# Second-layer head pipeline: which engine clears the query padding and the block-diagonal sample weights, with the slot waits around it

A Trainium2 kernel in Tile, reviewed for correctness before it was run.

## The reference

~~~python
import jax, jax.numpy as jnp
from jax import lax
import numpy as np
D_MODEL = 2048
BATCH = 1
SEQ = 256
DEPTH = 2
DEC_BATCH = 1
DEC_SEQ = 32
PAST_LEN = 128
CHUNK = 64
N_MIXERS = 2
N_A_LAYERS = (DEPTH + 1) // 2
N_B_LAYERS = DEPTH // 2
EXPAND = 2
GM_WIDTH = EXPAND * D_MODEL
GM_BLOCK = 128
GM_GROUPS = 16
GM_GROUP_DIM = GM_WIDTH // GM_GROUPS
SB_HEADS = 16
SB_HEAD_DIM = D_MODEL // SB_HEADS
SB_WIDTH = SB_HEADS * SB_HEAD_DIM
SB_Q_BLOCK = 128
NORM_EPS = 1e-6
LN_EPS = 1e-5
kernel_name = "stickbreak_gmlp_hybrid_stream_step"
def rms_norm(x, g):
    xf = x.astype(jnp.float32)
    y = xf * lax.rsqrt(jnp.mean(xf * xf, axis=-1, keepdims=True) + NORM_EPS)
    return (y * g.astype(jnp.float32)).astype(x.dtype)
def layer_norm(x, g, b):
    xf = x.astype(jnp.float32)
    mu = jnp.mean(xf, axis=-1, keepdims=True)
    xc = xf - mu
    var = jnp.mean(xc * xc, axis=-1, keepdims=True)
    y = xc * lax.rsqrt(var + LN_EPS) * g.astype(jnp.float32) + b.astype(jnp.float32)
    return y.astype(x.dtype)
def chunk_causal_mask(n):
    pos = jnp.arange(n)
    return (pos[None, :] // CHUNK) <= (pos[:, None] // CHUNK)
def gmlp_branch(h, w_in, ln_g, ln_b, w_s, b_s, w_out):
    bsz, seq_len, _ = h.shape
    blk = min(seq_len, GM_BLOCK)
    n_blk = seq_len // blk
    proj = jnp.einsum('bld,de->ble', h, w_in)
    u, v, z = jnp.split(proj, 3, axis=-1)
    u = jax.nn.gelu(u)
    v = layer_norm(jax.nn.gelu(v), ln_g, ln_b)
    w = w_s[:, :blk, :blk] * chunk_causal_mask(blk).astype(w_s.dtype)
    vb = v.reshape(bsz, n_blk, blk, GM_GROUPS, GM_GROUP_DIM)
    mixed = jnp.einsum('gts,bnsgc->bntgc', w, vb) + b_s[:, :blk].T[None, None, :, :, None]
    s = u * mixed.reshape(bsz, seq_len, GM_WIDTH)
    y = s * jax.nn.silu(z)
    return jnp.einsum('ble,ed->bld', y, w_out), v
def stick_breaking_attend(q, k, v, q_offset):
    tq = q.shape[1]
    scale = SB_HEAD_DIM ** -0.5
    outs = []
    for start in range(0, tq, SB_Q_BLOCK):
        stop = min(start + SB_Q_BLOCK, tq)
        n_keys = q_offset + stop
        qb = q[:, start:stop].astype(jnp.float32)
        kb = k[:, :n_keys].astype(jnp.float32)
        vb = v[:, :n_keys].astype(jnp.float32)
        logits = jnp.einsum('bqhd,bkhd->bhqk', qb, kb) * scale
        t_pos = q_offset + jnp.arange(start, stop)
        s_pos = jnp.arange(n_keys)
        strict = s_pos[None, :] < t_pos[:, None]
        log_fail = jnp.where(strict, jax.nn.log_sigmoid(-logits), 0.0)
        later_fail = lax.cumsum(log_fail, axis=3, reverse=True) - log_fail
        weights = jnp.where(strict, jnp.exp(jax.nn.log_sigmoid(logits) + later_fail), 0.0)
        outs.append(jnp.einsum('bhqk,bkhd->bqhd', weights, vb))
    return jnp.concatenate(outs, axis=1).astype(v.dtype)
def sb_branch(h, w_in, w_out, cache_k, cache_v):
    bsz, seq_len, _ = h.shape
    proj = jnp.einsum('bld,de->ble', h, w_in)
    q, k, v, z = jnp.split(proj, 4, axis=-1)
    q = q.reshape(bsz, seq_len, SB_HEADS, SB_HEAD_DIM)
    k = k.reshape(bsz, seq_len, SB_HEADS, SB_HEAD_DIM)
    v = v.reshape(bsz, seq_len, SB_HEADS, SB_HEAD_DIM)
    if cache_k is None:
        o = stick_breaking_attend(q, k, v, 0)
    else:
        k_all = jnp.concatenate([cache_k.astype(k.dtype), k], axis=1)
        v_all = jnp.concatenate([cache_v.astype(v.dtype), v], axis=1)
        o = stick_breaking_attend(q, k_all, v_all, cache_k.shape[1])
    y = o.reshape(bsz, seq_len, SB_WIDTH) * jax.nn.silu(z)
    return jnp.einsum('ble,ed->bld', y, w_out), k, v
def setup_inputs(seed: int = 0) -> dict:
    key = jax.random.key(seed)
    ks = jax.random.split(key, 16)
    f32 = jnp.float32
    x_prompt = jax.random.normal(ks[0], (BATCH, SEQ, D_MODEL), f32)
    x_sample = jax.random.normal(ks[1], (DEC_BATCH, DEC_SEQ, D_MODEL), f32)
    cache_sb_k = jax.random.normal(ks[2], (N_B_LAYERS, DEC_BATCH, PAST_LEN, SB_HEADS, SB_HEAD_DIM), f32)
    cache_sb_v = jax.random.normal(ks[3], (N_B_LAYERS, DEC_BATCH, PAST_LEN, SB_HEADS, SB_HEAD_DIM), f32)
    norm_g = 1.0 + 0.02 * jax.random.normal(ks[4], (DEPTH, D_MODEL), f32)
    final_norm_g = 1.0 + 0.02 * jax.random.normal(ks[5], (D_MODEL,), f32)
    gm_w_in = jax.random.normal(ks[6], (N_A_LAYERS, D_MODEL, 3 * GM_WIDTH), f32) * D_MODEL ** -0.5
    gm_ln_g = 1.0 + 0.02 * jax.random.normal(ks[7], (N_A_LAYERS, GM_WIDTH), f32)
    gm_ln_b = 0.02 * jax.random.normal(ks[8], (N_A_LAYERS, GM_WIDTH), f32)
    gm_w_s = jax.random.normal(ks[9], (N_A_LAYERS, GM_GROUPS, GM_BLOCK, GM_BLOCK), f32) * GM_BLOCK ** -0.5
    gm_b_s = 1.0 + 0.02 * jax.random.normal(ks[10], (N_A_LAYERS, GM_GROUPS, GM_BLOCK), f32)
    gm_w_out = jax.random.normal(ks[11], (N_A_LAYERS, GM_WIDTH, D_MODEL), f32) * GM_WIDTH ** -0.5
    sb_w_in = jax.random.normal(ks[12], (N_B_LAYERS, D_MODEL, 4 * SB_WIDTH), f32) * D_MODEL ** -0.5
    sb_w_out = jax.random.normal(ks[13], (N_B_LAYERS, SB_WIDTH, D_MODEL), f32) * SB_WIDTH ** -0.5
    return {"x_prompt": x_prompt, "x_sample": x_sample, "cache_sb_k": cache_sb_k, "cache_sb_v": cache_sb_v,
            "norm_g": norm_g, "final_norm_g": final_norm_g,
            "gm_w_in": gm_w_in, "gm_ln_g": gm_ln_g, "gm_ln_b": gm_ln_b, "gm_w_s": gm_w_s, "gm_b_s": gm_b_s,
            "gm_w_out": gm_w_out, "sb_w_in": sb_w_in, "sb_w_out": sb_w_out}
def reference(x_prompt, x_sample, cache_sb_k, cache_sb_v, norm_g, final_norm_g,
              gm_w_in, gm_ln_g, gm_ln_b, gm_w_s, gm_b_s, gm_w_out, sb_w_in, sb_w_out):
    xp, xs = x_prompt, x_sample
    gm_v_rows = []
    kp_rows, vp_rows, ks_rows, vs_rows = [], [], [], []
    for i in range(DEPTH):
        hp = rms_norm(xp, norm_g[i])
        hs = rms_norm(xs, norm_g[i])
        j = i // N_MIXERS
        if i % N_MIXERS == 0:
            dp, _ = gmlp_branch(hp, gm_w_in[j], gm_ln_g[j], gm_ln_b[j], gm_w_s[j], gm_b_s[j], gm_w_out[j])
            ds, v_new = gmlp_branch(hs, gm_w_in[j], gm_ln_g[j], gm_ln_b[j], gm_w_s[j], gm_b_s[j], gm_w_out[j])
            gm_v_rows.append(v_new)
        else:
            dp, kp, vp = sb_branch(hp, sb_w_in[j], sb_w_out[j], None, None)
            ds, kn, vn = sb_branch(hs, sb_w_in[j], sb_w_out[j], cache_sb_k[j], cache_sb_v[j])
            kp_rows.append(kp)
            vp_rows.append(vp)
            ks_rows.append(kn)
            vs_rows.append(vn)
        xp = xp + dp
        xs = xs + ds
    y_prompt = rms_norm(xp, final_norm_g)
    y_sample = rms_norm(xs, final_norm_g)
    k_prompt_new = jnp.stack(kp_rows)
    v_prompt_new = jnp.stack(vp_rows)
    k_sample_new = jnp.stack(ks_rows)
    v_sample_new = jnp.stack(vs_rows)
    gm_v_sample = jnp.stack(gm_v_rows)
    return (y_prompt, y_sample, k_prompt_new, v_prompt_new, k_sample_new, v_sample_new, gm_v_sample)
_first_inputs = setup_inputs
def setup_inputs(seed=0):
    import zlib
    import numpy as np
    out = dict(_first_inputs(seed))
    spreads = {}
    factors = {}
    for name, (base, spread) in spreads.items():
        noise = np.random.default_rng([zlib.crc32(name.encode()), seed]).standard_normal(out[name].shape)
        drawn = base * np.exp(spread * noise) if base else spread * noise
        out[name] = __import__('jax').numpy.asarray(drawn.astype(out[name].dtype))
    for name, factor in factors.items():
        out[name] = (out[name] * factor).astype(out[name].dtype)
    return out
_narrow_inputs = setup_inputs
def setup_inputs(seed=0):
    out = dict(_narrow_inputs(seed))
    wider = {'final_norm_g': 3.08, 'gm_ln_g': 3.18, 'gm_ln_b': 3.19, 'gm_b_s': 8.16}
    for name, times in wider.items():
        mean = out[name].mean()
        out[name] = (mean + times * (out[name] - mean)).astype(out[name].dtype)
    return out
_drawn_inputs = setup_inputs
def setup_inputs(seed=0):
    import zlib
    import numpy as np
    out = dict(_drawn_inputs(seed))
    spreads = {}
    factors = {}
    for name, (base, spread) in spreads.items():
        noise = np.random.default_rng([zlib.crc32(name.encode()), seed]).standard_normal(out[name].shape)
        drawn = base * np.exp(spread * noise) if base else spread * noise
        out[name] = __import__('jax').numpy.asarray(drawn.astype(out[name].dtype))
    for name, factor in factors.items():
        out[name] = (out[name] * factor).astype(out[name].dtype)
    return out
~~~

## The kernel before

This version deadlocked:

~~~text
DeadlockException: Deadlock detected!
Tile cache_9833 (needed by I-9834, InstDMACopy from kernel.py::508) is waiting for a slot of tag 'cache' (without tag= or offset=, a tile's tag is its name) of pool 'tq' (bufs=2); all of that tag's slots are held by cache_9524, cache_9606.
Tile raw_9955 (needed by I-9956, InstDMACopy from kernel.py::76) is waiting for a slot of tag 'raw' (without tag= or offset=, a tile's tag is its name) of pool 'wr' (bufs=4); all of that tag's slots are held by raw_9803, raw_9842, raw_9872, raw_9925.
If the tiles on a line above must be live at the same time, raise bufs= for their tag or give some of them another tag.
  line 731, in kernel: with tile.TileContext(nc) as tc:
~~~

~~~python
from contextlib import ExitStack
import concourse.bass as bass
import concourse.tile as tile
from concourse import mybir
from concourse._compat import with_exitstack
from concourse.masks import make_identity
F32 = mybir.dt.float32
F32R = mybir.dt.float32r
AF = mybir.ActivationFunctionType
ALU = mybir.AluOpType
P = 128
D = 2048
T = 288
TP = 256
TS = 32
GW = 4096
NG = 16
NH = 16
PAST = 128
KD = D // P
HK = 8
NORM_EPS = 1e-6
LN_EPS = 1e-5
SCALE = float(P) ** -0.5
LG = 448
LA = 256
LB = 288
LC = 416
NEG = -1e30
LN_EXP = "natural_log_exp_and_others"
@with_exitstack
def encoder(ctx, tc, xT, gcols, win1, wout1, win2, wout2, lngb, ws, bs, cache, yT, kT_o, vT_o, gmv_o):
    nc = tc.nc
    PS = bass.MemoryType.PSUM
    const = ctx.enter_context(tc.tile_pool(name="const", bufs=1))
    hp = ctx.enter_context(tc.tile_pool(name="hp", bufs=KD))
    vp = ctx.enter_context(tc.tile_pool(name="vp", bufs=NG))
    wr = ctx.enter_context(tc.tile_pool(name="wr", bufs=4))
    wsp = ctx.enter_context(tc.tile_pool(name="wsp", bufs=6))
    ps_acc = ctx.enter_context(tc.tile_pool(name="ps_acc", bufs=3, space=PS))
    ps_t = ctx.enter_context(tc.tile_pool(name="ps_t", bufs=2, space=PS))
    ps_l = ctx.enter_context(tc.tile_pool(name="ps_l", bufs=2, space=PS))
    ps_o = ctx.enter_context(tc.tile_pool(name="ps_o", bufs=1, space=PS))
    V, A, G, PE, SP = nc.vector, nc.scalar, nc.gpsimd, nc.tensor, nc.sync
    halves = []
    def queue(ap, n=2):
        for i in range(n):
            halves.append(ap[:, i * HK * P:(i + 1) * HK * P])
    NCT = GW // P
    for c in range(NCT):
        queue(win1[NCT + c])
    for part in range(2):
        for c in range(16 * part, 16 * part + 16):
            queue(win1[c])
            queue(win1[2 * NCT + c])
        for m in range(KD):
            queue(wout1[part, m])
    order2 = []
    for h in range(NH):
        order2 += [("k", h), ("q", h), ("v", h)]
        if h:
            order2.append(("z", h - 1))
    order2.append(("z", NH - 1))
    col2 = {"q": 0, "k": NH, "v": 2 * NH, "z": 3 * NH}
    for nm, h in order2:
        queue(win2[col2[nm] + h])
    for m in range(KD):
        queue(wout2[m])
    raws, parts = {}, {}
    nxt = {"load": 0, "split": 0, "mm": 0}
    LOAD_AHEAD, SPLIT_AHEAD = 7, 4
    def load_to(j):
        while nxt["load"] <= min(j, len(halves) - 1):
            i = nxt["load"]
            t = wr.tile([P, HK * P], F32, tag="raw", name="raw")
            SP.dma_start(out=t, in_=halves[i])
            raws[i] = t
            nxt["load"] += 1
    def split_to(j):
        while nxt["split"] <= min(j, len(halves) - 1):
            i = nxt["split"]
            load_to(i)
            raw = raws.pop(i)
            hi = wsp.tile([P, HK, P], F32R, tag="whi", name="whi")
            lo = wsp.tile([P, HK, P], F32R, tag="wlo", name="wlo")
            r3 = raw.rearrange("p (k c) -> p k c", k=HK)
            A.activation(out=hi, in_=r3, func=AF.Copy)
            V.tensor_tensor(out=lo, in0=r3, in1=hi.bitcast(F32), op=ALU.subtract)
            parts[i] = (hi, lo)
            nxt["split"] += 1
    events = {}
    step = [0]
    def at(s, when, fn):
        events.setdefault((s, when), []).append(fn)
    def fire(when):
        for fn in events.pop((step[0], when), []):
            fn()
    def products(ps, rhs, k, w, kk, first, last):
        hi, lo = w
        x = rhs[k]
        PE.matmul(ps, hi[:, kk, :], x[:, 0, :], start=first, stop=False)
        PE.matmul(ps, hi[:, kk, :], x[:, 1, :], start=False, stop=False)
        PE.matmul(ps, lo[:, kk, :], x[:, 0, :], start=False, stop=last)
    six = [True]
    def bank():
        i = step[0] % 6 if six[0] else 0
        if i < 3:
            return ps_acc.tile([P, T], F32, tag="acc", name="acc")
        if i < 5:
            return ps_l.tile([P, T], F32, tag="lg", name="accl")
        return ps_o.tile([P, T], F32, tag="o", name="acco")
    def project(rhs, nhalf=2, defer=False):
        fire("pre")
        ps = bank()
        n = nhalf * HK
        rest = None
        for b in range(nhalf):
            j = nxt["mm"]
            load_to(j + LOAD_AHEAD)
            split_to(j + SPLIT_AHEAD - (1 if defer else 0))
            w = parts.pop(j)
            for kk in range(HK):
                k = b * HK + kk
                if defer and k == n - 1:
                    def rest(w=w, k=k, kk=kk):
                        products(ps, rhs, k, w, kk, False, True)
                    continue
                products(ps, rhs, k, w, kk, k == 0, k == n - 1)
            nxt["mm"] += 1
        fire("post")
        step[0] += 1
        return ps, rest
    def rsqrt(out, v, tmp, src, scale, bias, bias_col):
        A.activation(out=tmp, in_=src, func=AF.Ln, scale=scale, bias=bias_col)
        V.tensor_scalar(out=v, in0=src, scalar1=scale, scalar2=bias, op0=ALU.mult, op1=ALU.add)
        A.activation(out=out, in_=tmp, func=AF.Exp, scale=-0.5)
        V.scalar_tensor_tensor(out=tmp, in0=out, scalar=-0.5, in1=out, op0=ALU.mult, op1=ALU.mult)
        V.tensor_tensor(out=tmp, in0=tmp, in1=v, op=ALU.mult)
        V.scalar_tensor_tensor(out=out, in0=tmp, scalar=1.5, in1=out, op0=ALU.add, op1=ALU.mult)
    def token_rstd(ps, pool, tags=("rv", "rt")):
        v = pool.tile([P, T], F32, tag=tags[0], name="rv")
        r = const.tile([P, T], F32, tag="rstd", name="rstd")
        t = pool.tile([P, T], F32, tag=tags[1], name="rt")
        rsqrt(r, v, t, ps, 1.0 / D, NORM_EPS, eps[:, 0:1])
        return r
    def token_sums(parts):
        ps = ps_t.tile([P, T], F32, tag="t", name="ss")
        for i, a in enumerate(parts):
            PE.matmul(ps, ones, a, start=i == 0, stop=i == len(parts) - 1)
        return ps
    with tc.manual_schedule():
        g_sb = const.tile([P, 3 * KD], F32, tag="gcols", name="g_sb")
        SP.dma_start(out=g_sb, in_=gcols)
        ones = const.tile([P, P], F32, tag="ones", name="ones")
        G.memset(ones, 1.0)
        eps = const.tile([P, 2], F32, tag="eps", name="eps")
        G.memset(eps[:, 0:1], NORM_EPS)
        G.memset(eps[:, 1:2], LN_EPS)
        ident = const.tile([P, P], F32, tag="ident", name="ident")
        make_identity(nc, ident)
        def split_act(dst, src, scale):
            A.activation(out=dst[:, 0, :], in_=src, func=AF.Copy, scale=scale)
            V.scalar_tensor_tensor(
                out=dst[:, 1, :], in0=src, scalar=scale, in1=dst[:, 0, :].bitcast(F32),
                op0=ALU.mult, op1=ALU.subtract,
            )
        def split_plain(dst, src):
            A.activation(out=dst[:, 0, :], in_=src, func=AF.Copy)
            V.tensor_tensor(out=dst[:, 1, :], in0=src, in1=dst[:, 0, :].bitcast(F32), op=ALU.subtract)
        h = {}
        x1 = {}
        rstd = [None]
        with ExitStack() as l1:
            yp = l1.enter_context(tc.tile_pool(name="yp", bufs=16))
            tp = l1.enter_context(tc.tile_pool(name="tp", bufs=2))
            t1 = l1.enter_context(tc.tile_pool(name="t1", bufs=1))
            xs = [yp.tile([P, 2, T], F32, tag="y", name="x") for _ in range(KD // 2)]
            w3 = [[None] * 4 for _ in range(3)]
            def x_load(i, a=0, n=2):
                SP.dma_start(out=xs[i][:, a:a + n, :], in_=xT[:, 2 * i + a:2 * i + a + n, :])
            def w_load(m, q, a=0, n=4):
                if a == 0:
                    w3[m][q] = vp.tile([P, 4 * P], F32, tag="v", name="w3")
                src = halves[2 * m + q // 2][:, (q % 2) * 4 * P:(q % 2 + 1) * 4 * P]
                SP.dma_start(out=w3[m][q][:, a * P:(a + n) * P], in_=src[:, a * P:(a + n) * P])
            w_load(0, 0, 0, 2)
            x_load(0, 0, 1)
            x_load(0, 1, 1)
            w_load(0, 0, 2, 2)
            for q in range(4):
                if q:
                    x_load(2 * q)
                    w_load(0, q)
                x_load(2 * q + 1)
                w_load(1, q)
                w_load(2, q)
            warm = ps_t.tile([P, P], F32, tag="t", name="warm")
            for _ in range(8):
                PE.matmul(warm, ones, ones, start=True, stop=True)
            nxt["load"] = nxt["split"] = nxt["mm"] = 6
            load_to(9)
            ps3 = []
            for m in range(3):
                ps3.append(bank())
                step[0] += 1
            wt3 = {}
            def w_split(m, q, a=0, n=4):
                if q % 2 == 0 and a == 0:
                    wt3[m] = (wsp.tile([P, HK, P], F32R, tag="whi", name="whi"),
                              wsp.tile([P, HK, P], F32R, tag="wlo", name="wlo"))
                r3 = w3[m][q].rearrange("p (k c) -> p k c", k=4)[:, a:a + n, :]
                ks = slice(q % 2 * 4 + a, q % 2 * 4 + a + n)
                hi, lo = wt3[m]
                A.activation(out=hi[:, ks, :], in_=r3, func=AF.Copy)
                V.tensor_tensor(out=lo[:, ks, :], in0=r3, in1=hi[:, ks, :].bitcast(F32), op=ALU.subtract)
            def x_split(k):
                h[k] = hp.tile([P, 2, T], F32R, tag="h", name="h")
                split_act(h[k], xs[k // 2][:, k % 2, :], g_sb[:, k:k + 1])
            for q in range(4):
                if q:
                    w_split(0, q)
                else:
                    w_split(0, 0, 0, 2)
                for k in range(4 * q, 4 * q + 4):
                    x_split(k)
                    if k == 1:
                        w_split(0, 0, 2, 2)
                w_split(1, q)
                w_split(2, q)
                for m in range(3):
                    for k in range(4 * q, 4 * q + 4):
                        products(ps3[m], h, k, wt3[m], k % HK, k == 0, k == KD - 1)
            split_to(8)
            acc = const.tile([P, T], F32, tag="acc", name="acc1")
            sq = []
            def squares(qs):
                for q in qs:
                    s = vp.tile([P, 2, T], F32, tag="v", name="sq")
                    s2 = vp.tile([P, 2, T], F32, tag="v", name="sq2")
                    A.activation(out=s, in_=xs[2 * q], func=AF.Square)
                    A.activation(out=s2, in_=xs[2 * q + 1], func=AF.Square)
                    V.tensor_tensor(out=s, in0=s, in1=s2, op=ALU.add)
                    sq.append(s)
            def squares_end():
                squares((2, 3))
                V.tensor_tensor(out=sq[0], in0=sq[0], in1=sq[1], op=ALU.add)
                V.tensor_tensor(out=sq[2], in0=sq[2], in1=sq[3], op=ALU.add)
                V.tensor_tensor(out=sq[0], in0=sq[0], in1=sq[2], op=ALU.add)
                V.tensor_tensor(out=acc, in0=sq[0][:, 0, :], in1=sq[0][:, 1, :], op=ALU.add)
            at(3, "pre", lambda: squares((0, 1)))
            at(4, "pre", squares_end)
            def first_rstd():
                A.preload_act_table_set(LN_EXP)
                rstd[0] = token_rstd(token_sums([acc]), t1)
            at(4, "post", first_rstd)
            vg, zt = {}, {}
            stats = t1.tile([P, 3, NG, 6], F32, tag="stats", name="stats")
            def v_tile(c, ps, s):
                def evac():
                    t = tp.tile([P, T], F32, tag="vt", name="vt")
                    V.tensor_tensor(out=t, in0=ps, in1=rstd[0], op=ALU.mult)
                    A.activation(out=t, in_=t, func=AF.Gelu_apprx_tanh)
                    st["v"] = t
                g, half = divmod(c, 2)
                def turn():
                    if half == 0:
                        zt[g] = yp.tile([P, 9, 32, 2], F32, tag="y", name="zb")
                    V.transpose(out=zt[g][:, :, :, half], in_=st["v"].rearrange("p (j a) -> p j a", a=32))
                    if half == 0:
                        return
                    z = zt.pop(g)
                    d = tc.dram_tile([T, 2 * P], F32, name="vd")
                    for q in range(4):
                        G.dma_start(
                            out=d[:, 64 * q:64 * q + 64].rearrange("(j a) e -> a j e", a=32),
                            in_=z[32 * q:32 * q + 32].rearrange("a j b m -> a j (b m)"),
                        )
                    t = vp.tile([P, 3, 2 * P], F32, tag="v", name="vg")
                    G.dma_start(out=t[:, 0:2, :], in_=d[0:TP, :].rearrange("(k p) e -> p k e", p=P))
                    for m in range(4):
                        G.dma_start(out=t[32 * m:32 * m + 32, 2, :], in_=d[TP:T, :])
                    vg[g] = t
                def keep():
                    for b in range(3):
                        V.bn_stats(out=stats[:, b, g, :], in_=vg[g][:, b, :])
                    if c == NCT - 1:
                        ln_stats()
                st = {}
                e = max(s + 1, 6 + s // 2)
                at(e, "pre", evac)
                at(e, "post", turn)
                if half:
                    at(e + 3, "pre", keep)
            mv = t1.tile([P, 3, 2], F32, tag="mv", name="mv")
            lr = t1.tile([P, 3], F32, tag="lr", name="lr")
            def ln_stats():
                A.preload_act_table_set(LN_EXP)
                for b in range(3):
                    V.bn_aggr(out=mv[:, b, :], in_=stats[:, b, :, :])
                var = t1.tile([P, 3], F32, tag="lv", name="lv")
                tmp = t1.tile([P, 3], F32, tag="lt", name="lt")
                rsqrt(lr, var, tmp, mv[:, :, 1], 1.0, LN_EPS, eps[:, 1:2])
            grp, wd, vd4 = {}, {}, {}
            def group_loads(g):
                w = tp.tile([P, P], F32, tag="ws", name="ws")
                G.memset(w[64:128, 0:64], 0.0)
                G.dma_start(out=w[0:64, :], in_=ws[g, 0:64, :])
                G.dma_start(out=w[64:128, 64:P], in_=ws[g, 64:128, 64:P])
                if g % 2 == 0:
                    d = tp.tile([P, P], F32, tag="wd", name="wd", bufs=1)
                    G.memset(d, 0.0)
                    for m in range(4):
                        G.dma_start(out=d[32 * m:32 * m + 32, 32 * m:32 * m + 32], in_=ws[g + m // 2, 0:32, 0:32])
                    wd[g // 2] = d
                b = tp.tile([P, P], F32, tag="bs", name="bs")
                G.dma_start(out=b, in_=bs[g:g + 1, :].to_broadcast([P, P]))
                gb = tp.tile([P, 2, 2 * P], F32, tag="gb", name="gb")
                G.dma_start(out=gb, in_=lngb[g:g + 1, :, :].to_broadcast([P, 2, 2 * P]))
                grp[g] = (w, b, gb)
            at(25, "pre", lambda: group_loads(0))
            at(27, "pre", lambda: group_loads(1))
            for c in range(NCT):
                ps = ps3[c] if c < 3 else project(h)[0]
                v_tile(c, ps, c)
            def group_norm(g):
                w, b, gb = grp[g]
                t = vg[g]
                for i in range(3):
                    V.tensor_scalar(
                        out=t[:, i, :], in0=t[:, i, :], scalar1=mv[:, i, 0:1], scalar2=lr[:, i:i + 1],
                        op0=ALU.subtract, op1=ALU.mult,
                    )
                V.tensor_tensor(out=t, in0=t, in1=gb[:, 0:1, :].to_broadcast([P, 3, 2 * P]), op=ALU.mult)
                V.tensor_tensor(out=t, in0=t, in1=gb[:, 1:2, :].to_broadcast([P, 3, 2 * P]), op=ALU.add)
                G.dma_start(out=gmv_o[:, g * 2 * P:(g + 1) * 2 * P], in_=t[0:32, 2, :])
                if g % 2 == 0:
                    vd4[g // 2] = tp.tile([P, P], F32, tag="vd4", name="vd4", bufs=1)
                for m in (2 * (g % 2), 2 * (g % 2) + 1):
                    r = slice(32 * m, 32 * m + 32)
                    G.tensor_copy(out=vd4[g // 2][r], in_=t[r, 2, :].rearrange("p (c m) -> p m c", m=2)[:, m % 2])
            y = {}
            mts = {}
            def m_of(g):
                if g not in mts:
                    mts[g] = tp.tile([P, 2, T], F32, tag="mt", name="mt")
                return mts[g]
            def group_mix(g, mx):
                st = {}
                def mix():
                    pm = ps_t.tile([P, 2, TP], F32, tag="t", name="pm")
                    w = grp[g][0]
                    v = vg[g].rearrange("p k (c m) -> p k m c", m=2)
                    for half in range(2):
                        for k in range(2):
                            PE.matmul(
                                pm[:, half, k * P:(k + 1) * P], v[:, k, half], w,
                                start=half == k == 0, stop=True, skip_group_check=True,
                            )
                    st["pm"] = pm
                def bias():
                    V.tensor_tensor(
                        out=m_of(g)[:, :, 0:TP].rearrange("p h (k t) -> p h k t", k=2),
                        in0=st["pm"].rearrange("p h (k t) -> p h k t", k=2),
                        in1=grp[g][1].unsqueeze(1).unsqueeze(1).to_broadcast([P, 2, 2, P]), op=ALU.add,
                    )
                at(mx, "post", mix)
                at(mx + 1, "pre", bias)
            def sample_mix(i, mx):
                st = {}
                def mix():
                    pm = ps_t.tile([P, 4, 32], F32, tag="t", name="pms")
                    PE.matmul(pm, vd4[i], wd[i], start=True, stop=True)
                    st["pm"] = pm
                def bias():
                    for h in range(2):
                        V.tensor_tensor(
                            out=m_of(2 * i + h)[:, :, TP:T], in0=st["pm"][:, 2 * h:2 * h + 2, :],
                            in1=grp[2 * i + h][1][:, 0:TS].unsqueeze(1).to_broadcast([P, 2, TS]), op=ALU.add,
                        )
                at(mx, "post", mix)
                at(mx + 1, "pre", bias)
            def c_tile(c, s):
                g, half = divmod(c, 2)
                mx = mix_step(g)
                st = {}
                if half == 0:
                    group_mix(g, mx)
                    if g % 2 == 0:
                        sample_mix(g // 2, mx)
                    if g + 2 < NG:
                        at(mx + 1, "pre", lambda: group_loads(g + 2))
                def u_evac():
                    u = tp.tile([P, T], F32, tag="vt", name="ut")
                    V.tensor_tensor(out=u, in0=st["u"], in1=rstd[0], op=ALU.mult)
                    A.activation(out=u, in_=u, func=AF.Gelu_apprx_tanh)
                    st["g"] = u
                at(s + 1, "pre", u_evac)
                def z_evac():
                    z = tp.tile([P, T], F32, tag="zt", name="zt")
                    V.tensor_tensor(out=z, in0=st["z"], in1=rstd[0], op=ALU.mult)
                    th = t1.tile([P, T], F32, tag="rv", name="th")
                    A.activation(out=th, in_=z, func=AF.Tanh, scale=0.5)
                    V.scalar_tensor_tensor(out=z, in0=th, scalar=1.0, in1=z, op0=ALU.add, op1=ALU.mult)
                    V.scalar_tensor_tensor(out=z, in0=z, scalar=0.5, in1=st["g"], op0=ALU.mult, op1=ALU.mult)
                    st["s"] = z
                at(s + 2, "pre", z_evac)
                def finish():
                    m = mts[g][:, half, :]
                    V.tensor_tensor(out=m, in0=m, in1=st["s"], op=ALU.mult)
                    t = yp.tile([P, 2, T], F32R, tag="y", name="y")
                    split_plain(t, m)
                    y[c] = t
                    if half:
                        mts.pop(g)
                at(max(s + 2, mx + 1), "pre", finish)
                return st
            acc2 = const.tile([P, T], F32, tag="acc", name="acc2")
            def out_tile(part, m, ps):
                if part == 0:
                    xr = tp.tile([P, T], F32, tag="zt", name="xr")
                    G.dma_start(out=xr, in_=xT[:, m, :])
                def evac():
                    if part == 0:
                        if m % 2 == 0:
                            x1[m // 2] = vp.tile([P, 2, T], F32, tag="v", name="x1")
                        x = x1[m // 2][:, m % 2, :]
                        V.tensor_tensor(out=x, in0=ps, in1=xr, op=ALU.add)
                        return
                    x = x1[m // 2][:, m % 2, :]
                    V.tensor_tensor(out=x, in0=ps, in1=x, op=ALU.add)
                    h2[m] = hp.tile([P, 2, T], F32R, tag="h", name="h2")
                    split_act(h2[m], x, g_sb[:, KD + m:KD + m + 1])
                    s = vp.tile([P, T], F32, tag="v", name="sq")
                    A.activation(out=s, in_=x, func=AF.Square)
                    if m == 0:
                        V.tensor_copy(out=acc2, in_=s)
                    else:
                        V.tensor_tensor(out=acc2, in0=acc2, in1=s, op=ALU.add)
                return evac
            h2 = {}
            s0 = step[0]
            def group_base(g):
                return s0 + 4 * g + KD * (g // 8)
            def mix_step(g):
                return max(group_base(g), s0 + 4 + (g == 1))
            for g in range(NG):
                at(max(group_base(g - g % 2) - 2 + g % 2, s0 + 3), "pre", lambda g=g: group_norm(g))
            for part in range(2):
                for c in range(16 * part, 16 * part + 16):
                    st = c_tile(c, step[0])
                    st["u"], _ = project(h)
                    st["z"], _ = project(h)
                yy = [None] * 16
                class Late:
                    def __getitem__(self, k, part=part):
                        return y[16 * part + k]
                rest = []
                for m in range(KD):
                    ps, r = project(Late(), defer=m < 2)
                    at(step[0] if m else step[0] + 1, "pre", out_tile(part, m, ps))
                    if r:
                        rest.append(r)
                    if m == 1:
                        for r in rest:
                            r()
        with ExitStack() as l2:
            yq = l2.enter_context(tc.tile_pool(name="yq", bufs=10))
            tq = l2.enter_context(tc.tile_pool(name="tq", bufs=2))
            tr = l2.enter_context(tc.tile_pool(name="tr", bufs=1))
            six[0] = False
            def second_rstd():
                A.preload_act_table_set(LN_EXP)
                rstd[0] = token_rstd(token_sums([acc2]), tr, ("za", "os"))
            at(step[0], "post", second_rstd)
            mask = tr.tile([P, LG], F32, tag="mask", name="mask")
            G.memset(mask, 1.0)
            for a, n in ((0, P), (LB, P), (LC, TS)):
                G.affine_select(
                    out=mask[:, a:a + n], in_=mask[:, a:a + n], compare_op=ALU.is_gt, fill=0.0,
                    base=0, pattern=[[1, n]], channel_multiplier=-1,
                )
            nmask = tr.tile([P, LG], F32, tag="nmask", name="nmask")
            V.tensor_scalar(out=nmask, in0=mask, scalar1=-1.0, scalar2=-NEG, op0=ALU.add, op1=ALU.mult)
            tri_f = tr.tile([P, 2, P], F32, tag="wq", name="trif")
            G.memset(tri_f, -1.0)
            G.affine_select(
                out=tri_f[:, 0, :], in_=tri_f[:, 0, :], compare_op=ALU.is_ge, fill=0.0,
                base=0, pattern=[[-1, P]], channel_multiplier=1,
            )
            tri = tr.tile([P, 2, P], F32R, tag="tri", name="tri")
            V.tensor_copy(out=tri, in_=tri_f)
            y2 = {}
            hd = {}
            first_of = [0] * 4 + [4] * 4 + [8] * 4 + [12] * 3 + [15]
            sg = {}
            def group_of(i):
                f = first_of[i]
                return sg.setdefault(f, {}), i - f, i == NH - 1 or first_of[i + 1] != f
            def shared(i, what):
                gr, m, _ = group_of(i)
                if what not in gr:
                    gr[what] = tr.tile([P, P], F32, tag=what + "4", name=what + "4")
                    if what == "w":
                        G.memset(gr[what], 0.0)
                return gr[what], slice(32 * m, 32 * m + 32)
            def head_loads(i):
                t = tq.tile([P, 2, P], F32, tag="cache", name="cache")
                G.dma_start(out=t, in_=cache[i])
                hd[i] = {"cache": t}
            def parts_of(src, n, tag):
                t = tr.tile([P, 2, n], F32R, tag=tag, name=tag)
                split_plain(t, src)
                return t
            def three(out, a, b):
                PE.matmul(out, a[:, 0, :], b[:, 0, :], start=True, stop=False, skip_group_check=True)
                PE.matmul(out, a[:, 0, :], b[:, 1, :], start=False, stop=False, skip_group_check=True)
                PE.matmul(out, a[:, 1, :], b[:, 0, :], start=False, stop=True, skip_group_check=True)
            def scaled(ps, tag, extra=None, n=T):
                t = tq.tile([P, n], F32, tag=tag, name=tag)
                if extra is None:
                    V.tensor_tensor(out=t, in0=ps, in1=rstd[0], op=ALU.mult)
                else:
                    V.scalar_tensor_tensor(out=t[:, 0:T], in0=ps, scalar=extra, in1=rstd[0], op0=ALU.mult, op1=ALU.mult)
                return t
            def v_head(i, ps, s):
                def evac():
                    t = scaled(ps, "vT")
                    G.dma_start(out=vT_o[i], in_=t)
                    z = tr.tile([P, 9, 32], F32, tag="vz", name="vz")
                    V.transpose(out=z, in_=t.rearrange("p (j a) -> p j a", a=32))
                    d = tc.dram_tile([T, P], F32, name="vd2")
                    for q in range(4):
                        G.dma_start(
                            out=d[:, 32 * q:32 * q + 32].rearrange("(j a) e -> a j e", a=32),
                            in_=z[32 * q:32 * q + 32],
                        )
                    vt = tq.tile([P, 2, P], F32, tag="vtok", name="vtok")
                    G.dma_start(out=vt, in_=d[0:TP, :].rearrange("(k p) e -> p k e", p=P))
                    v4, r = shared(i, "v")
                    G.dma_start(out=v4[r, :], in_=d[TP:T, :])
                    hd[i]["v"] = vt
                def keep():
                    hd[i]["vs"] = parts_of(hd[i]["v"][:, 0, :], P, "vs")
                at(s + 1, "pre", evac)
                at(s + 3, "pre", keep)
            def k_head(i, ps, s):
                def evac():
                    t = scaled(ps, "kT")
                    G.dma_start(out=kT_o[i], in_=t)
                    hd[i]["k"] = t
                    hd[i]["ks"] = parts_of(t[:, 0:P], P, "ks")
                at(s + 1, "pre", evac)
            def q_head(i, ps, s):
                def evac():
                    t = scaled(ps, "qT", SCALE, T + TS)
                    G.memset(t[:, T:T + TS], 0.0)
                    hd[i]["q"] = t
                    hd[i]["qs"] = parts_of(t[:, 0:TP], TP, "qs")
                at(s + 1, "pre", evac)
                def logits():
                    q, k = hd[i]["q"], hd[i]["k"]
                    lg = ps_l.tile([P, LG], F32, tag="lg", name="lg")
                    three(lg[:, 0:LA], hd[i]["ks"], hd[i]["qs"])
                    two = lg[:, LA:LG].rearrange("p (a b) -> p a b", b=TS)[:, 0:6:5, :]
                    PE.matmul(two, hd[i]["cache"][:, 0, :], q[:, TP:T + TS], start=False, stop=True, skip_group_check=True)
                    PE.matmul(lg[0:TS, LC:LG], k[:, TP:T], q[:, TP:T], start=False, stop=True, skip_group_check=True)
                    PE.matmul(lg[:, LB:LC], k[:, P:TP], q[:, P:TP], start=False, stop=True, skip_group_check=True)
                    hd[i]["lg"] = lg
                at(s + 1, "post", logits)
                def fails():
                    lg = hd[i]["lg"]
                    a = vp.tile([P, LG], F32, tag="v", name="la")
                    A.activation(out=a, in_=lg, func=AF.Abs)
                    A.activation(out=a, in_=a, func=AF.Exp, scale=-1.0)
                    A.activation(out=a, in_=a, func=AF.Ln, bias=1.0)
                    V.scalar_tensor_tensor(out=a, in0=lg, scalar=0.0, in1=a, op0=ALU.max, op1=ALU.add)
                    V.tensor_tensor(out=a, in0=a, in1=mask, op=ALU.mult)
                    sp = tr.tile([P, 2, LG], F32R, tag="sp", name="sp")
                    split_plain(sp, a)
                    hd[i]["sp"] = sp
                at(s + 2, "pre", fails)
                def cumsum():
                    lg, sp = hd[i]["lg"], hd[i]["sp"]
                    for j in range(2):
                        PE.matmul(lg, tri[:, 0, :], sp[:, j, :], start=False, stop=True, skip_group_check=True)
                    for j in range(2):
                        PE.matmul(lg[:, P:LB], tri[:, 1, :], sp[:, j, LB:LG], start=False, stop=True, skip_group_check=True)
                at(s + 3, "post", cumsum)
                def weights():
                    w = vp.tile([P, LG], F32, tag="v", name="w")
                    V.scalar_tensor_tensor(out=w, in0=hd[i]["lg"], scalar=0.0, in1=nmask, op0=ALU.min, op1=ALU.add)
                    A.activation(out=w, in_=w, func=AF.Exp)
                    hd[i]["w"] = w
                    hd[i]["ws"] = parts_of(w[:, 0:LA], LA, "wq")
                    w4, r = shared(i, "w")
                    V.tensor_copy(out=w4[r, r], in_=w[0:TS, LC:LG])
                at(s + 4, "pre", weights)
                def values():
                    w, v = hd[i]["w"], hd[i]["v"]
                    o = ps_o.tile([P, TP], F32, tag="o", name="o")
                    three(o, hd[i]["vs"], hd[i]["ws"])
                    PE.matmul(o[:, P:TP], v[:, 1, :], w[:, LB:LC], start=False, stop=True, skip_group_check=True)
                    hd[i]["o"] = o
                    gr, m, end = group_of(i)
                    if m == 0:
                        gr["o"] = ps_t.tile([P, 4, TS], F32, tag="t", name="os")
                    PE.matmul(
                        gr["o"][:, m, :], hd[i]["cache"][:, 1, :], w[:, LA:LB], start=m == 0, stop=True, skip_group_check=True,
                    )
                    if end:
                        n = 32 * (m + 1)
                        PE.matmul(
                            gr["o"][:, 0:m + 1, :], gr["v"][0:n, :], gr["w"][0:n, 0:n],
                            start=False, stop=True, skip_group_check=True,
                        )
                at(s + 4, "post", values)
            def z_head(i, ps, s):
                def evac():
                    z = scaled(ps, "zT")
                    a = tr.tile([P, T], F32, tag="za", name="za")
                    A.activation(out=a, in_=z, func=AF.Abs)
                    A.activation(out=a, in_=a, func=AF.Exp, scale=-1.0)
                    A.activation(out=a, in_=a, func=AF.Ln, bias=1.0)
                    V.scalar_tensor_tensor(out=a, in0=z, scalar=0.0, in1=a, op0=ALU.min, op1=ALU.subtract)
                    A.activation(out=a, in_=a, func=AF.Exp)
                    V.tensor_tensor(out=z[:, 0:TP], in0=z[:, 0:TP], in1=a[:, 0:TP], op=ALU.mult)
                    z4, r = shared(i, "z")
                    V.tensor_tensor(out=z4[:, r], in0=z[:, TP:T], in1=a[:, TP:T], op=ALU.mult)
                    hd[i]["z"] = z
                at(s + 1, "pre", evac)
                def finish():
                    o = tr.tile([P, TP], F32, tag="os", name="os")
                    V.tensor_tensor(out=o, in0=hd[i]["o"], in1=hd[i]["z"][:, 0:TP], op=ALU.mult)
                    pool, tag = (hp, "h") if i == NH - 1 else (yq, "yq") if i % 3 else (vp, "v")
                    t = pool.tile([P, 2, T], F32R, tag=tag, name="y2")
                    split_plain(t[:, :, 0:TP], o)
                    y2[i] = t
                    hd.pop(i)
                    gr, m, end = group_of(i)
                    if end:
                        o = tr.tile([P, 4, TS], F32, tag="o4", name="o4")
                        z = gr["z"].rearrange("p (m t) -> p m t", m=4)
                        V.tensor_tensor(out=o[:, 0:m + 1], in0=gr["o"][:, 0:m + 1], in1=z[:, 0:m + 1], op=ALU.mult)
                        for j in range(m + 1):
                            split_plain(y2[i - m + j][:, :, TP:T], o[:, j, :])
                        sg.pop(first_of[i])
                at(max(s + 1, qstep[i] + 5), "pre", finish)
            qstep = {}
            head_loads(0)
            for nm, i in order2:
                ps, _ = project(h2)
                s = step[0] - 1
                if nm == "k":
                    if i + 1 < NH:
                        head_loads(i + 1)
                    k_head(i, ps, s)
                elif nm == "v":
                    v_head(i, ps, s)
                elif nm == "q":
                    qstep[i] = s
                    q_head(i, ps, s)
                else:
                    z_head(i, ps, s)
            acc3 = const.tile([P, T], F32, tag="acc", name="acc3")
            last = [acc3]
            def last_tile(m, ps):
                def evac():
                    x = x1[m // 2][:, m % 2, :]
                    V.tensor_tensor(out=x, in0=ps, in1=x, op=ALU.add)
                    s = tr.tile([P, T], F32, tag="os", name="sq3")
                    A.activation(out=s, in_=x, func=AF.Square)
                    if m == 0:
                        V.tensor_copy(out=acc3, in_=s)
                    elif m == KD - 1:
                        last.append(s)
                    else:
                        V.tensor_tensor(out=acc3, in0=acc3, in1=s, op=ALU.add)
                    A.activation(out=x, in_=x, func=AF.Copy, scale=g_sb[:, 2 * KD + m:2 * KD + m + 1])
                return evac
            rest = []
            for m in range(KD):
                ps, r = project(y2, defer=m < 2)
                at(step[0] if m else step[0] + 1, "pre", last_tile(m, ps))
                if r:
                    rest.append(r)
                if m == 1:
                    for r in rest:
                        r()
            fire("pre")
            r3 = token_rstd(token_sums(last), tr, ("za", "os"))
            for a, n in [(0, 1), (1, 1)] + [(m, 2) for m in range(2, KD, 2)]:
                x = x1[a // 2][:, a % 2:a % 2 + n, :]
                V.tensor_tensor(out=x, in0=x, in1=r3.unsqueeze(1).to_broadcast([P, n, T]), op=ALU.mult)
                SP.dma_start(out=yT[:, a:a + n, :], in_=x)
    assert not events, sorted(events)
def kernel(x_prompt, x_sample, cache_sb_k, cache_sb_v, norm_g, final_norm_g,
           gm_w_in, gm_ln_g, gm_ln_b, gm_w_s, gm_b_s, gm_w_out, sb_w_in, sb_w_out):
    import numpy as np
    import concourse.bacc as bacc
    from concourse.bass_utils import run_bass_kernel_spmd
    a = np.asarray
    def cols(w, n):
        k = w.shape[0] // P
        return np.ascontiguousarray(a(w).reshape(k, P, n, P).transpose(2, 1, 0, 3).reshape(n, P, k * P))
    def gains(v):
        return a(v).reshape(KD, P).T
    def groups(v):
        return a(v)[0].reshape(NG, 2, 4, 32).transpose(0, 2, 3, 1).reshape(NG, 2 * P)
    x = np.concatenate([a(x_prompt)[0], a(x_sample)[0]], axis=0)
    wo1 = a(gm_w_out)[0]
    bsr = a(gm_b_s)[0]
    arrays = {
        "xT": np.ascontiguousarray(x.T.reshape(KD, P, T).transpose(1, 0, 2)),
        "gcols": np.ascontiguousarray(np.concatenate(
            [gains(norm_g[0]), gains(norm_g[1]), gains(final_norm_g)], axis=1)),
        "win1": cols(a(gm_w_in)[0], 3 * GW // P),
        "wout1": np.stack([cols(wo1[:GW // 2], KD), cols(wo1[GW // 2:], KD)]),
        "win2": cols(a(sb_w_in)[0], 4 * NH),
        "wout2": cols(a(sb_w_out)[0], KD),
        "lngb": np.ascontiguousarray(np.stack(
            [groups(gm_ln_g), groups(gm_ln_b)], axis=1)),
        "ws": np.ascontiguousarray(a(gm_w_s)[0].transpose(0, 2, 1)),
        "bs": np.ascontiguousarray(bsr),
        "cache": np.ascontiguousarray(np.stack(
            [a(cache_sb_k)[0, 0].transpose(1, 2, 0), a(cache_sb_v)[0, 0].transpose(1, 0, 2)], axis=2)),
    }
    nc = bacc.Bacc("TRN2", target_bir_lowering=False, num_devices=1)
    ins = {n: nc.dram_tensor(f"in_{n}", v.shape, F32, kind="ExternalInput").ap() for n, v in arrays.items()}
    shapes = {"yT": (P, KD, T), "kT_o": (NH, P, T), "vT_o": (NH, P, T), "gmv_o": (TS, GW)}
    outs = {n: nc.dram_tensor(f"out_{n}", s, F32, kind="ExternalOutput").ap() for n, s in shapes.items()}
    with tile.TileContext(nc) as tc:
        encoder(tc, **ins, **outs)
    r = run_bass_kernel_spmd(nc, [{f"in_{n}": v for n, v in arrays.items()}], core_ids=[0])
    got = {n: a(r.results[0][f"out_{n}"]) for n in shapes}
    y = got["yT"].transpose(2, 1, 0).reshape(T, D)
    k = got["kT_o"].transpose(2, 0, 1)
    v = got["vT_o"].transpose(2, 0, 1)
    c = np.ascontiguousarray
    return (
        c(y[:TP])[None], c(y[TP:])[None],
        c(k[:TP])[None, None], c(v[:TP])[None, None],
        c(k[TP:])[None, None], c(v[TP:])[None, None],
        c(got["gmv_o"].reshape(TS, NG, 4, 32, 2).transpose(0, 1, 4, 2, 3).reshape(TS, GW))[None, None],
    )
~~~

## The change

The kernel runs a gMLP layer and a stick-breaking attention layer for 256 prompt and 32 sample tokens under a hand-written schedule, with events fired before and after each projection step. The change moves two zero fills of the attention layer from GpSimd to VectorE: the 32 padding columns of each scaled query tile, and the shared `w4` tile that collects four heads' sample weights on its diagonal. GpSimd then issues only DMAs in the head loop, and between its prefetch of the next head's cache and the slot's last reader only the `kT_o` store, so the prefetch can wait for a slot without holding back work that VectorE or TensorE needs.

~~~diff
--- before.py
+++ after.py
@@ -500,9 +500,9 @@
                 gr, m, _ = group_of(i)
                 if what not in gr:
                     gr[what] = tr.tile([P, P], F32, tag=what + "4", name=what + "4")
                     if what == "w":
-                        G.memset(gr[what], 0.0)
+                        V.memset(gr[what], 0.0)
                 return gr[what], slice(32 * m, 32 * m + 32)
             def head_loads(i):
                 t = tq.tile([P, 2, P], F32, tag="cache", name="cache")
                 G.dma_start(out=t, in_=cache[i])
@@ -552,9 +552,9 @@
                 at(s + 1, "pre", evac)
             def q_head(i, ps, s):
                 def evac():
                     t = scaled(ps, "qT", SCALE, T + TS)
-                    G.memset(t[:, T:T + TS], 0.0)
+                    V.memset(t[:, T:T + TS], 0.0)
                     hd[i]["q"] = t
                     hd[i]["qs"] = parts_of(t[:, 0:TP], TP, "qs")
                 at(s + 1, "pre", evac)
                 def logits():
~~~

## The check

The check is the build for the chip, then a run in the instruction-level simulator with its race detector on. The run must end, and the outputs must be finite and agree with the reference within bounds. The ways it can end:

A. it passes
B. a data race: two accesses to the same memory (SBUF, PSUM or DRAM) that nothing orders, a PSUM bank conflict among them
C. a semaphore race: a wait that different increments can meet, or an increment or clear that is not ordered with a wait and can change what the wait sees
D. deadlock or hang: instructions wait on each other for ever, whether the build finds the cycle, the simulator stops, or the run times out
E. NaN or inf turns up in an output or on the way
F. wrong values: finite, but they differ from the reference by more than the check allows
G. a read of memory that was never written or still holds another tile's data, or an access out of bounds
H. the build refuses the kernel: no space, an operand or instruction that the hardware rules do not allow, or a check of the builder such as low-precision accumulation
I. the chip stops the program with an error

## The review, before the run

**Slot waits on `cache` (two slots).** Count layer-2 steps from k0=0: q0=1, v0=2, and for i≥1 k_i=4i-1, q_i=4i, v_i=4i+1, z_{i-1}=4i+2. `head_loads(i + 1)` is issued after step 4i-1. It needs the slot of head i-1, whose last reader is `values` at step q_{i-1}+4. That is step 4i post, or step 5 post for head 0. The GpSimd queue therefore blocks on purpose, and a cycle needs `values(i-1)` to depend on a GpSimd instruction issued inside that window.

In the old version, the window from step 3 to step 5 held `G.memset(gr[what], 0.0)` from `weights(0)` at (5, pre). VectorE stopped at `V.tensor_copy(out=w4[r, r], ...)`. `keep(0)` comes after it in VectorE order and makes `vs`, which `values(0)` reads. That closes the reported cycle, with heads 0 and 1 holding the slots. The query fill sat in the same window.

With both fills on VectorE, the window holds only `G.dma_start(out=kT_o[i], in_=t)`. No reader waits on it before `kT` wraps two heads later. The `vtok` and `v4` loads of head i-1 are issued at step 4i-2 (step 3 pre for head 0), before the blocking load. Group starts at heads 4, 8, 12 and 15 repeat the head-0 case and are cured the same way.

**Other slots allocated before their release.** Deferred projections load raw j+7 while j+3 is unsplit, five tiles against four. Only the SP load queue waits there, and the split it needs already has its data. `wsp` peaks at five of six.

**Single-buffer tags of `tr`.**
- `ks` lives 4i to 4i+1, `qs` within step 4i+1, `sp` 4i+2 to 4i+3 (one step later for head 0), and `vs` and `wq` within 4i+4.
- `w4` for heads 0–3 is last read at step 16 and refilled at step 20.
- `v4` is last read at step 16 and rewritten at step 18; `z4` at 19 and 23.

**`vp` and `yq`.** `x1` holds eight of sixteen `vp` slots and `y2` takes five (0, 3, 6, 9, 12). Three remain for `la` and `w`. `yq` needs exactly its ten. `y2[15]` takes an `hp` slot once the last projection over `h2` is done.

**PSUM.** The pools use 3+2+2+1 = 8 banks. `lg` starts with one `start=True`; later writes to other columns overwrite because their bits are clear, as the Trainium skill's "PSUM — Partial Sum Buffer" describes. The 64-column matmul through `[:, 0:6:5, :]` writes columns 256–287 and 416–447 on all partitions. The latter get zeros from the query padding, so rows 32–127 are finite before `AF.Abs`. All 448 columns are then written before `cumsum` accumulates. `os` starts at `m == 0`; later heads use fresh columns, and the block-diagonal product adds onto set bits. `o` is released at step 4i+7 and taken again at 4i+8.

**Uninitialised reads.** The padding is filled in the evacuation, before `logits`. `w4` is filled whole before its first diagonal copy. The group of three reads only rows 0–95. Sample columns of `y2` are completed by the group's last `finish`, at 63 pre for heads 12–14 and 65 pre for head 15, ahead of the deferred k=15 product.

**Numerics and layout.** `tri` is -1 for p≥i, which gives l_i minus the softplus sum over later keys and itself, matching the reference. Columns 128–287 subtract the totals of 288–447 in matching order. The strict mask is i>p, and masked entries become exp(-1e30)=0. The interleave `64q+2b+m` agrees with `groups` and the host's unpacking.

**Space and legality.** Layer-2 pools come to about 206.6 KiB per partition, under the roughly 208 usable. The edit adds no tile. FP32 memsets on VectorE into SBUF are ordinary, and their ordering against readers is generated by the framework.

The place deserving least trust is still `head_loads`, because its slot wait points forward in the written order.

A 0.84, B 0.02, C 0.01, D 0.05, E 0.01, F 0.04, G 0.01, H 0.01, I 0.01

Forecast: A.

## The result

The version passed the check. It also gave the right result on a Trainium2 chip.

## Why

The earlier version and this one differ only in the engine of two zero fills. The earlier one was refused with "Deadlock detected!"; this one passed. So the two moves together removed the cycle. The single moves were not run.

**The old cycle, in code order.** The layer-2 steps are k0=0, q0=1, v0=2, k1=3, q1=4, v1=5, z0=6.

1. `head_loads(2)` is issued after step 3. Its `cache` tile is the third on two slots, so it waits for head 0's tile.
2. `weights(0)` fires at step 5 "pre". Its `G.memset` of `w4` stood behind that load in the GpSimd queue, and `V.tensor_copy(out=w4[r, r], in_=w[0:TS, LC:LG])` needs that fill.
3. `keep(0)` fires at the same point. It was registered later, so its VectorE subtract for `vs` stands behind that copy.
4. `values(0)` fires at step 5 "post". It starts with `three(o, hd[i]["vs"], hd[i]["ws"])` and then reads `cache[:, 1, :]` of head 0.

The holder's last reader therefore comes after the waiter in code order. It hung on a fill queued behind the waiter. The message fits: the `cache` numbers step by 82 and then 227, against one and three projections between the first loads. Every later gap holds four. The `raw` line fits as a consequence, because VectorE, which makes the splits, had stopped.

**Why it holds now.** The load still waits for a later reader. The only other GpSimd work between it and `values(0)` is `G.dma_start(out=kT_o[i], in_=t)` of head 1, and no operand of `values(0)` comes from it. The loads of `vtok` and `v4` for head 0 were issued at step 3 "pre", ahead of the blocking load.

For i ≥ 2 the window runs from step 4i-1 to step 4i "post", and the value loads of head i-1 are at 4i-2. A `w4` fill falls in that window for heads 4, 8 and 12. Putting any producer that `values` needs up to its read of the cache on GpSimd inside the window would rebuild the cycle.

**The query fill.** `V.memset(t[:, T:T + TS], 0.0)` for head 1 also lay in the first window. The padding's reader, `logits(1)`, fires at step 5 "post", registered after `values(0)`. By this order that fill did not close the printed cycle. Whether moving it was needed is not run.

**The moved fills.** VectorE now writes the fill and then the diagonal copy or the split, in that order. `w4` for heads 0–3 is last read at step 16 and refilled at step 20, so the fill's slot wait points backward. Without the query fill, PSUM columns 416–447 would take products of unwritten padding, and `AF.Abs` reads all 448 columns.

**PSUM.** The logits bank has one `start=True`. Later writes to other columns find clear bits and overwrite, the matmul into `lg[0:TS, LC:LG]` adds onto the zeros just written there, and `cumsum` then adds. The Trainium skill's "PSUM — Partial Sum Buffer" gives this rule. A second `start=True` on other columns would clear the bits, and `cumsum` would overwrite logits.

**Not settled.** Three cache slots, or either fill alone, were not run.

## On a chip

The chip run gave the right result, so for that run nothing on correctness is left open. One thing a chip run tests on silicon is a VectorE instruction reading what the previous one wrote, as the multiply by `mask` in `fails` does: the Trainium skill's "VectorE: DVE Perf Modes" measured stale reads on silicon where no semaphore stood between two such instructions. Speed is shown by nothing here.

## The review in hindsight

The forecast was right. The deciding step was placing each event on a step number and listing what GpSimd still issues between the blocking load and the slot's last reader: "the window holds only `G.dma_start(out=kT_o[i], in_=t)`". It also noted that the `vtok` and `v4` loads come before that load.

Two details are loose. "Group starts at heads 4, 8, 12 and 15 repeat the head-0 case" is wrong for head 15. The guard `if i + 1 < NH` means no load follows k15, and the last one, `head_loads(15)`, waits for `values(13)` at step 56, while `weights(15)` is at step 64.

"The query fill sat in the same window" is true, but the review did not say whether that fill closed the cycle. The order of registration at step 5 "post" puts `values(0)` before `logits(1)`, so by code order it did not. Neither point touches the outcome.

## What to carry to other kernels

When a prefetch waits for a slot whose last reader comes later in the code, list everything the same in-order queue issues between the two. Under a hand-written schedule, as with `tc.manual_schedule()` here, nothing in that list may feed the reader, even through another engine's queue order. A small memset is enough to close the loop, and moving it to the engine that uses the tile can open it. When two lines move together, a pass does not tell which one mattered.
